# A change to a kernel

A Trainium2 kernel in raw Bass. Each change is traced through the code before it is run; then its result is given, and at the end why.

## The inputs

From the reference program:

~~~python
D_MODEL = 2048
BATCH = 1
SEQ = 256
DEPTH = 1
N_HEADS = 8
N_KV_HEADS = 2
HEAD_DIM = 128
ATTN_WIDTH = N_HEADS * HEAD_DIM
KV_WIDTH = N_KV_HEADS * HEAD_DIM
ROPE_THETA = 500000.0
ROPE_FRACTION = 4
IDX_HEADS = 16
IDX_DIM = 64
TOPK_MAX = 256
Q_BLOCK = 128
POOL_GROUPS = 4
POOL_WINDOWS = (2, 4, 8, 16)
POOL_WIDTH = D_MODEL - ATTN_WIDTH
POOL_GROUP_DIM = POOL_WIDTH // POOL_GROUPS
MIX_WIDTH = ATTN_WIDTH + POOL_WIDTH
N_EXPERT_GROUPS = 4
EXPERTS_PER_GROUP = 8
N_EXPERTS = N_EXPERT_GROUPS * EXPERTS_PER_GROUP
EXPERT_TOPK = 2
D_EXPERT = 512
NORM_EPS = 1e-6
PROJ_SPLITS = (ATTN_WIDTH, KV_WIDTH, KV_WIDTH, IDX_HEADS * IDX_DIM, IDX_DIM, IDX_HEADS, POOL_WIDTH)
PROJ_WIDTH = sum(PROJ_SPLITS)
DEPTH_2 = 2
BLOCK = 128
LRU_WIDTH = 1024
LRU_BLOCKS = 8
LRU_BLOCK_DIM = LRU_WIDTH // LRU_BLOCKS
CONV_WIDTH = 4
LRU_C = 8.0
SWA_Q_HEADS = 16
SWA_KV_HEADS = 2
SWA_HEAD_DIM = 64
SWA_GROUP = SWA_Q_HEADS // SWA_KV_HEADS
SWA_WIDTH = SWA_Q_HEADS * SWA_HEAD_DIM
WINDOW = 128
def setup_inputs(seed=0):
    out = dict(first_inputs(seed))
    for name, value in second_inputs(seed + 1).items():
        if name != "x":
            out[name + "_2"] = value
    return out
def setup_inputs(seed=0):
    import zlib
    import numpy as np
    out = dict(_drawn_inputs(seed))
    spreads = {}
    factors = {'norm1_g': 5.511,
     'q_norm_g': 8.0,
     'k_norm_g': 8.0,
     'pool_scale': 5.719,
     'norm2_g': 3.677,
     'l0_gate_x_b_2': 64.0,
     'l0_gate_a_b_2': 64.0,
     'l0_sinks_2': 7.796,
     'l1_q_norm_2': 8.0,
     'l1_kv_norm_2': 8.0,
     'l1_lambda_q1_2': 21.667,
     'l1_lambda_q2_2': 17.362,
     'l1_subln_2': 36.375,
     'l0_conv_b_2': 3.555}
    for name, (base, spread) in spreads.items():
        noise = np.random.default_rng([zlib.crc32(name.encode()), seed]).standard_normal(out[name].shape)
        drawn = base * np.exp(spread * noise) if base else spread * noise
        out[name] = __import__('jax').numpy.asarray(drawn.astype(out[name].dtype))
    for name, factor in factors.items():
        out[name] = (out[name] * factor).astype(out[name].dtype)
    return out
~~~

## The kernel

This version passes the check below. Parts that the changes do not touch are left out, as marked.

~~~python
from contextlib import ExitStack
import numpy as np
import concourse.bass as bass
from concourse import mybir
ALU = mybir.AluOpType
ACT = mybir.ActivationFunctionType
AX = mybir.AxisListType
F32 = mybir.dt.float32
F32R = mybir.dt.float32r
I32 = mybir.dt.int32
P = 128
D = 2048
S = 256
# ... lines 14 to 40 left out
CONST = {}
# ... lines 42 to 51 left out
def constants():
    t = np.zeros((P, NCONST), np.float32)
    def put(name, a):
        lo, n = CONST[name]
        t[:, lo:lo + n] = np.asarray(a, np.float32).reshape(P, n)
# ... lines 57 to 60 left out
    for n, (head, rd, theta) in enumerate(((128, 32, 500000.0), (64, 16, 500000.0), (64, 64, 10000.0))):
# ... lines 62 to 92 left out
LAST_OUT = ("wc", KD - 1)
FINAL = ((0, 4), (4, 4), (8, 4), (12, 2), (14, 2))
def evac_by(x):
    return "dve" if x[0] in ("bk", "p") or x == LAST_OUT else "act"
def sources(key, h):
    if key == ("bk",):
        return [((("bk", n)), h) for n in range(2)]
    if key == ("bv",):
        return [(("bv", 0, h), n) for n in range(2)]
# ... lines 102 to 104 left out
def gathered(key, i, out, src):
    if key == ("bk",):
        return (out.rearrange("p (k m) -> p k m", m=P)[:, :, 64 * i:64 * i + 64],
                src.rearrange("p (k m) -> p k m", m=P)[:, :, 0:64])
    if key == ("bv",):
# ... lines 110 to 115 left out
class Order:
    def __init__(self):
# ... lines 118 to 133 left out
        self.ahead = []
    def add(self, engine, *step):
        assert step not in self.at[engine], step
        self.steps[engine].append(step)
        self.at[engine][step] = len(self.steps[engine])
    def piece(self, key, h, floats, engine, *step):
# ... lines 140 to 142 left out
        self.pieces.append((self.units.index(key), h * floats, floats))
        self.freed_by.append((engine, step))
    def will_split_mix(self, name):
        self.ahead += [((name, n), h) for h in range(2) for n in range(2)]
        self.will_split([(name, n) for n in range(2, KD)])
    def will_split(self, keys):
        self.ahead += [(key, h) for key in keys for h in range(2)]
    def load(self, n=1, by="dve"):
        for key, h in self.ahead[:n]:
# ... lines 152 to 155 left out
            for unit, part in sources(key, h):
                self.halves[q].append(len(self.pieces))
                self.piece(unit, part, 6 * P if key[0] == "uq" else HALF, by, "lo", q)
            self.add("act", "hi", q)
            self.add(by, "lo", q)
            self.lo_by.append(by)
        del self.ahead[:n]
# ... lines 163 to 172 left out
    def mix_head(self, name, *groups):
# ... lines 174 to 179 left out
        self.split_mix(name, *groups)
        self.misc.append(("ssum", name))
    def proj(self, x, halves=None, post=None, loads=1, between=None, first=0):
# ... lines 183 to 185 left out
        for i, q in enumerate(halves):
            if i < first:
                continue
            step = ("proj", x) if i == len(halves) - 1 else ("part", x, i)
# ... lines 190 to 195 left out
        self.acc.append(("proj", x))
        self.add(evac_by(x), "evac", x)
        if x[0] in ("bs", "lx", "lg", "dk", "dg", "mg"):
# ... lines 199 to 201 left out
        if post == "res":
            if x != LAST_OUT:
                self.add("dve", "res", x)
            if x == ("wb", KD - 1):
                self.split_input(x)
            elif x[0] == "wb":
# ... lines 208 to 210 left out
            if x[0] == "wc":
# ... lines 212 to 225 left out
        if post == "res" and x[0] != "wp":
            if x[0] == "wo":
# ... lines 228 to 231 left out
    def add_squares(self, x):
        if x[1] and x != LAST_OUT:
            self.add("dve", "sqsum", x)
        if x == ("wb", KD - 1):
            self.lagged.append((1, self.sum_squares, x))
        elif x[1] == KD - 1 or x == ("wc", KD - 2):
# ... lines 238 to 243 left out
    def split_mix(self, name, *groups):
        for c in groups:
            self.add("act", "mh", name, c)
            self.add("dve", "ml", name, c)
# ... lines 248 to 255 left out
    def turn_values(self, x):
        self.add("pe", "bvT")
        self.misc.append(("bvT",))
        self.add("dve", "bvT")
# ... lines 260 to 288 left out
def ada_before(b):
    return b - 1 if b >= 8 and b > 8 else ADA_FIRST[ADA_FIRST.index(b) - 1] if b < 8 else ADA_FIRST[-1]
PAIRS = ("v", "dv")
def order_a():
# ... lines 293 to 329 left out
    o.will_split([("p", n) for n in range(8)])
# ... lines 331 to 352 left out
    rest = [(("k", 0), "nr"), (("k", 1), "nr"), (("v", 0), None), (("kw", 0), "r")]
    rest += [(("qi", n), "r") for n in range(8)] + [(("q", n), "q") for n in range(8)]
    for x, _ in rest:
        o.will_split([(*x, 0), (*x, 1)] if x[0] in PAIRS else [x])
    o.ahead += [(("wo", n), h) for h in range(2) for n in range(KD)]
# ... lines 358 to 380 left out
    for n in range(8):
        o.proj(("p", n), between=shifts, first=int(n == 0))
    idx = [(qt, c) for qt in range(2) for c in range(8)]
    pool_at = {x: (n // 2, n % 2) for n, x in enumerate([("kw", 0)] + [("qi", n) for n in range(7)])}
# ... lines 385 to 387 left out
    def index():
        i = idx.pop(0)
        o.add("pe", "idx", i)
        o.add("act", "evac", ("idx", i))
        o.add("dve", "idx", i)
    def halfway(x):
        calls = [0]
        def step():
# ... lines 396 to 398 left out
            if calls[0] == 1 and x[1]:
                index()
        return step if x[0] == "q" else (lambda: between(ADA_RATE[2])) if x[0] == "qi" else between
    for x, post in rest:
        o.proj(x, post=post, between=halfway(x))
# ... lines 404 to 411 left out
        if x[0] == "q" and x[1]:
            index()
        if x[0] == "q" and x[1] >= 4:
            topk(0, x[1] - 4)
    o.split_mix("wo", 2, 3)
    ada(*left.pop(0))
    index()
    while len(left) % 4:
        ada(*left.pop(0))
    index()
    assert not idx
# ... lines 423 to 426 left out
    for n in range(KD):
        o.proj(("wp", n), halves=[o.halves_of["wo", n][0]], post="res", between=after if 0 < n < 14 else None)
        if n == 0:
            o.add("dve", "qrms")
            o.add("act", "qsqrt")
            o.add("dve", "qrec")
        if n < 4:
            topk(1, n)
        if n in (2, 4, 6, 8):
            o.job(n // 2 - 1)
        if n == 13:
            o.split_mix("wo", 0)
            while len(left) % 4 or 23 - len(left) // 4 < 19:
                if len(left) % 4 == 0:
                    ada_t(23 - len(left) // 4)
                ada(*left.pop(0))
        if n == 14:
            o.split_mix("wo", 1)
            if ("adaT", 23 - len(left) // 4) not in o.at["pe"]:
                ada_t(23 - len(left) // 4)
            o.add("dve", "cols")
    o.drain()
    shared[0], owed[0] = False, 0.0
    o.misc.append(("ssum", "wo"))
    def last():
        between(ADA_RATE[4])
    for n in range(KD):
        o.proj(("wo", n), halves=[o.halves_of["wo", n][1]], post="res", between=last)
        if n == 2:
            o.add("pe", "shiftW")
            o.add("dve", "shiftW")
        if not left and ("adaT", 23) not in o.at["pe"]:
            ada_t(23)
            o.add("dve", "gt2rows")
            o.add("pe", "gt2rows")
            o.add("act", "gt2rows")
            o.add("dve", "clear", 0)
    assert not left
    o.drain()
    o.add("dve", "ssum", "wo")
    o.add("act", "sqrtn", "wo")
    o.add("dve", "logits")
    for tt in range(NT):
        for q in range(4):
            o.add("pe", "h2t", (tt, q))
            o.acc.append(("h2t", (tt, q)))
            o.add("act", "evac", ("h2t", (tt, q)))
    o.add("dve", "top")
    o.add("act", "pexp")
    o.add("pe", "cum")
    o.misc.append(("cum",))
    o.add("dve", "clear", 1)
    o.add("dve", "place")
    o.add("pe", "keep_busy")
    o.add("dve", "pick")
    o.add("pe", "gather")
    o.add("pe", "beforeT")
    o.misc.append(("beforeT",))
    o.add("dve", "weights")
    o.add("dve", "list")
# ... lines 487 to 496 stand in the diff
    ahead += [("dv", n, h) for n in range(4) for h in range(2)]
    ahead += [(name, n) for name in ("dg", "mg") for n in range(8)]
    ahead += [("uq", 4), ("uq", 5), ("uq", 0), ("uq", 1), ("ukv", 0), ("ukv", 1)]
    ahead += [("uq", 2), ("uq", 3)]
    o.will_split(ahead)
    o.ahead += [(("ukv", n), h) for h in range(2) for n in (2, 3)]
    o.will_split_mix("wc")
    o.load(4, by="pool")
    o.add("dve", "weigh_out")
    for m in range(8):
        o.add("pe", "scat", m)
        for c in chunks_of(m):
            o.add("act", "hh", "moe", c)
    for m in range(8):
        o.add("act", "sqm", m)
    split = [c for m in range(8) for c in chunks_of(m)]
    for m in range(8):
        o.add("dve", "res", ("moe", m))
        if m > 1:
            o.add("dve", "hl", "moe", split.pop(0))
# ... lines 517 to 523 stand in the diff
                o.add("dve", "sqsum", ("moe", m))
        if n == 1:
            o.add("pe", "ssm")
            o.add("dve", "ssum", "moe")
            o.add("act", "sqrtn", "moe")
        if n == 2:
            o.add("dve", "rstd", "moe")
        if n == 3:
            o.add("pe", "rcol")
            o.add("dve", "rcol")
    o.proj(("bk",))
    o.proj(("bv",))
    o.lagged.append((1, o.turn_values, ("bv",)))
    jobs = [("b", g, hh, qt) for g in range(2) for hh in range(2) for qt in range(2)]
    def lru_gates(p):
        for n in (2 * p, 2 * p + 1):
            o.add("pe", "lgate", n)
            if n % 2:
                o.acc.append(("lgate", n))
            o.add("act", "evac", ("lgate", n))
            o.add("dve", "lruA", n)
    def lru_decay(p):
        o.add("act", "lruB", p)
        o.add("dve", "lruC", p)
    def lru_scan(p):
# ... lines 549 to 571 stand in the diff
    for n in range(KD):
        o.proj(("wb", n), post="res", first=int(n < 2))
    o.misc.append(("ssum", "cq"))
    for n in range(6):
        o.proj(("cq", n))
        o.lagged.append((2, o.sum_squares, ("cq", n)))
        if n == 1:
            o.add("dve", "ssum", "wb")
            o.add("act", "sqrtn", "wb")
        if n == 2:
            o.add("dve", "rstd", "wb")
    o.drain()
    o.add("dve", "ssum", "cq")
    o.add("act", "sqrtn", "cq")
    o.misc.append(("ssum", "ckv"))
    for n in range(4):
        o.proj(("ckv", n))
        o.lagged.append((1, o.sum_squares, ("ckv", n)))
        if n == 0:
            o.add("dve", "cqn")
    o.drain()
    o.add("dve", "ssum", "ckv")
    o.add("act", "sqrtn", "ckv")
    o.add("dve", "ckvn")
    o.misc.append(("rcol2",))
    o.proj(("kr", 0), post="r")
    o.add("pe", "rcol2")
    o.add("dve", "rcol2")
    latent = [("cq", c) for c in range(6)] + [("ckv", c) for c in range(4)]
    for x in [(name, n) for name in ("dk", "dq") for n in range(8)]:
        o.proj(x)
        if latent:
            z = latent.pop(0)
            o.add("act", "ch", *z)
            o.add("dve", "cl", *z)
    for n in range(4):
        o.proj(("dv", n))
    djobs = [("d", p, qt) for p in range(4) for qt in range(2)]
    def dnorm_squares(p):
        o.add("act", "dsq", p)
    def dnorm_sums(p):
        o.add("pe", "dn", p)
        o.misc.append(("dn", p))
        o.add("dve", "dn", p)
    def dnorm_apply(p):
        o.add("act", "dsqrt", p)
        o.add("dve", "dfin", p)
    for k, x in enumerate([(name, n) for name in ("dg", "mg") for n in range(8)]):
        o.proj(x)
        if k % 2 == 0:
            j = djobs.pop(0)
            o.job(j)
            if j[2] == 1:
                o.lagged.append((5, dnorm_squares, j[1]))
                o.lagged.append((6, dnorm_sums, j[1]))
                o.lagged.append((7, dnorm_apply, j[1]))
        if x == ("mg", 0):
            o.add("act", "silu", "dg", 0, 8)
    mjobs = [("m", hg, qt) for hg in range(2) for qt in range(2)]
    def q_up(u):
        for h, c in enumerate((2 * u, 2 * u + 1)):
            o.proj(("qn", c) if c < 8 else ("qr", c - 8), halves=[o.halves_of["uq", u][h]],
                   post=None if c < 8 else "r")
    def kv_up(u):
        for c in (2 * u, 2 * u + 1):
            o.proj(("kn", c), halves=[o.halves_of["ukv", u][0]], loads=c % 2)
        o.proj(("vm", u), halves=[o.halves_of["ukv", u][1]])
    o.add("act", "silu", "mg", 0, 8)
# ... lines 640 to 648 left out
    for c in range(4, 8):
        o.proj(("kn", c), halves=[o.halves_of["ukv", c // 2][0]], loads=c % 2)
    o.job(mjobs[2])
    for u in (2, 3):
        o.proj(("vm", u), halves=[o.halves_of["ukv", u][1]])
    o.split_mix("wc", 2, 3)
    o.job(mjobs[3])
    o.mix_head("wc", 0, 1)
    for n in range(KD):
        o.proj(("wc", n), post="res", first=int(n < 2))
    o.drain()
    o.add("dve", "ssum", "wc")
    o.add("act", "sqrtn", "wc")
    o.add("dve", "rstd", "wc")
# ... lines 663 to 670 left out
def program(nc, t):
    with ExitStack() as ctx:
# ... lines 673 to 678 left out
        low = sb("low", [P, 48, S])
# ... lines 680 to 691 left out
        assert arena_kib == parts_kib + land_kib[0] + 12 and arena_kib >= 8 * SLOTS
# ... lines 693 to 703 left out
        HH0, HL0 = (nc.alloc_sbuf_tensor_at(f"{n}x", [P, KD, S], F32R, offset=low_at + 1024 * KD * i)
                    for i, n in enumerate(("HH", "HL")))
# ... lines 706 to 710 left out
        def W(a, n=1):
# ... lines 712 to 715 left out
            assert a + n <= 48
            return low[:, a:a + n, :]
        def K(name, lo=0, n=None):
            at, size = CONST[name]
            return cst[:, at + lo:at + lo + (size - lo if n is None else n)]
        def C(name, lo=0, n=None):
            at, size = COLS[name]
            return col[:, at + lo:at + lo + (size - lo if n is None else n)]
# ... lines 724 to 752 left out
        MIX_HI, MIX_LO = (26, 12, 30, 16), (8, 38, 34, 22)
# ... lines 754 to 766 left out
        rcol, rq = small[:, 202:204], small[:, 204:206]
# ... lines 768 to 801 left out
        def mix_split(k, name, c, n=1):
            if name == "wb":
                hi, lo = MIX_HI[c // 4] + c % 4, MIX_LO[c // 4] + c % 4
                return lowR[:, hi:hi + n, :], lowR[:, lo:lo + n, :]
            return HHs[k][:, c:c + n, :], HLs[k][:, c:c + n, :]
        def latent_split(name, c):
            hi = {"cq": (0, 1, 2, 3, 60, 61), "ckv": (62, 63, 51, None)}[name][c]
            hi = rotR[:, :] if hi is None else cosR[:, hi, :] if hi < 4 else highR[:, hi - 48, :]
            at = (cCQ if name == "cq" else cCKV) + c
            return hi, lowR[:, at, :] if at < 48 else highR[:, at - 48, :]
# ... lines 812 to 832 left out
        def _(sp):
            sp.dma_start(col[:, :], t["cols"]).then_inc(table_in, 16)
            sp.dma_start(cst[:, 0:P], t["const"][:, 0:P]).then_inc(table_in, 16)
            def stream(k, o, src, tiles=None):
                for p, (u, lo, floats) in enumerate(o.pieces):
# ... lines 838 to 841 left out
                    sp.dma_start(land[k][:, slot, 0:floats], src[u, :, lo:lo + floats]).then_inc(unit_in[k][slot], 16)
                    if k == 0 and p == 5:
                        sp.dma_start(X[:, :, :], t["xT"]).then_inc(x_in, 16)
                    if o.units[u] == ("p", 3) and lo:
                        sp.dma_start(WR.rearrange("p k n -> p (k n)"), t["w_route"]).then_inc(aux_in, 16)
                        sp.dma_start(cst[:, P:NCONST], t["const"][:, P:NCONST]).then_inc(rest_in, 16)
                    if o.units[u] == ("bs", 0) and lo:
# ... lines 849 to 851 left out
                    if o.units[u] == ("wi", 0) and lo:
                        sp.wait_ge(done[0]["pe"], A.at["pe"][("proj", ("p", 7))])
# ... lines 854 to 857 left out
            for s in early + list(range(4, SLOTS)):
# ... lines 859 to 862 left out
                elif s == 4:
                    sp.wait_ge(done[0]["pe"], max(A.at["pe"][("proj", ("wo", KD - 1))], A.at["pe"][("adaT", 23)]))
# ... lines 865 to 878 left out
            for g, (c, n) in enumerate(FINAL):
# ... lines 880 to 883 left out
        def _(pe):
            def needs(k, engine, o, *step):
                pe.wait_ge(done[k][engine], o.at[engine][step])
# ... lines 887 to 920 left out
            def attention(k, o, kind, j, jobs):
                n = jobs.index(j)
                qt, nk = qt_of(j), keys_of(j)
                q = slice(P * qt, P * qt + P)
                if kind == "S":
                    if n:
                        needs(k, "dve", o, "soft", jobs[n - 1])
# ... lines 928 to 963 left out
                if kind == "T":
# ... lines 965 to 968 left out
                    if n:
                        needs(k, "act", o, "pt", jobs[n - 1])
# ... lines 971 to 974 left out
                if kind == "O":
                    needs(k, "act", o, "pt", j)
                    if n:
                        needs(k, "dve", o, "out", jobs[n - 1])
# ... lines 979 to 990 left out
            def product(k, o, x, i, bank):
# ... lines 992 to 998 left out
                elif name == "vm":
                    q, rows, cols, wide = o.halves_of["ukv", n][1], range(6, 10), slice(0, HALF), True
                elif name in ("wp", "wo"):
                    h = int(name == "wo")
                    q, rows, cols, wide = o.halves_of["wo", n][h], range(8 - 8 * h, 16 - 8 * h), slice(0, HALF), False
# ... lines 1004 to 1006 left out
                else:
                    q, rows, cols, wide = o.halves_of[x][i], range(8 * i, 8 * i + 8), slice(0, HALF), False
                    if name in ("wb", "wc"):
                        rows = range(8 - 8 * i, 16 - 8 * i)
                    last = i == 1
                needs(k, o.lo_by[q], o, "lo", q)
# ... lines 1013 to 1015 left out
                elif name in ("qn", "qr", "kn", "vm"):
# ... lines 1017 to 1022 left out
                if x == ("bq", 0):
                    order = [c - rows[0] for m in range(4 * i, 4 * i + 4) for c in chunks_of(m)]
                terms = [(a, b, c, kk) for kk in order for a, b, c in ((wh, HH, 0), (wl, HH, 1), (wh, HL, 2))]
                normed = {("p", 0): "x0", ("k", 0): "x", ("bq", 0): "moe", ("cq", 0): "wb"}.get(x)
                for tt in range(NT if wide else 1):
                    for z, (w, h, term, kk) in enumerate(terms):
# ... lines 1029 to 1032 left out
                        if x in (("wp", 0), ("wo", 0), ("wb", 0), ("wc", 0)) and term == 0 and kk % 4 == 0:
                            needs(k, "dve", o, "ml", "wo" if name == "wp" else name, rows[kk] // 4)
# ... lines 1035 to 1041 left out
            READ = {"adaT": "adaT", "wiT": "wi", "ssx": "ssx", "nrm": "nrm", "rot": "rot", "cum": "place", "ssum": "ssum", "rcol": "rcol", "dn": "dn", "bvT": "bvT", "qss": "qrms", "beforeT": "list", "rcol2": "rcol2"}
            FIRST_SS = (("wb", KD - 1), ("cq", 0), ("ckv", 0))
            LAST = {"cq": 5, "ckv": 3}
            def run(k, o):
                jobs = jobs_of(o)
                nr = [s[1] for s in o.steps["pe"] if s[0] == "nrm"]
                idx = [s[1] for s in o.steps["pe"] if s[0] == "idx"]
                def bank_of(step):
                    n = o.acc.index(step)
                    if n >= 2:
                        prev = o.acc[n - 2]
                        x = prev[1] if prev[0] == "proj" else prev
                        needs(k, evac_by(x), o, "evac", x)
                    return acc[n % 2]
                def misc_free(item):
                    n = o.misc.index(item)
# ... lines 1058 to 1060 left out
                for step in o.steps["pe"]:
                    what = step[0]
                    if what in ("S", "T", "O"):
                        attention(k, o, what, step[1], jobs)
                        continue
                    if what in ("proj", "part"):
                        x = step[1]
                        i = step[2] if what == "part" else {"v": 3, "dv": 3, "qn": 0, "qr": 0, "kn": 0, "vm": 0, "wp": 0, "wo": 0}.get(x[0], 1)
                        product(k, o, x, i, bank_of(("proj", x)))
# ... lines 1070 to 1094 left out
                    elif what == "bvT":
                        misc_free(step)
                        needs(k, "act", o, "evac", ("bv",))
# ... lines 1098 to 1113 left out
                    elif what == "logit":
                        n = step[1]
                        if n == 0:
                            misc_free(("ssum", "wo"))
                        needs(k, "dve", o, "res", ("wo", n))
# ... lines 1119 to 1121 left out
                    elif what == "ss" and step[1][0] == "wo":
# ... lines 1123 to 1127 left out
                    elif what == "ss" and step[1][0] == "wc":
                        x = step[1]
                        first = x != LAST_OUT
                        if first:
                            misc_free(("ssum", "wc"))
# ... lines 1133 to 1140 left out
                    elif what == "rwide":
                        needs(k, "dve", o, "rstd", "wc")
                        for tt in range(NT):
                            mm = pe.matmul(psM[:, P * tt:P * tt + P], ones[:, :], W(dRT)[:, 0, P * tt:P * tt + P], start=True, stop=True)
                    elif what == "ss":
# ... lines 1146 to 1149 left out
                        if x[0] in ("wo", "wb"):
# ... lines 1151 to 1170 left out
                    elif what in ("rcol", "rcol2"):
                        misc_free(step)
                        needs(k, "dve", o, "rstd", "moe" if what == "rcol" else "wb")
# ... lines 1174 to 1180 left out
                    elif what == "nrm":
# ... lines 1182 to 1184 left out
                        mm = pe.matmul(psM[:, 0:S], ones[:, :], W(aSQ + nr.index(x) % 2)[:, 0, :], start=True, stop=True)
                    elif what == "rot":
                        x = step[1]
                        n = o.early.index(step) if step in o.early else None
# ... lines 1189 to 1199 left out
                    elif what == "idx":
# ... lines 1201 to 1203 left out
                        i = idx.index(step[1])
                        if i:
                            needs(k, "act", o, "evac", ("idx", idx[i - 1]))
                        nk = P * (qt + 1)
                        for half in range(2):
                            r = slice(64 * half, 64 * half + 64)
                            mm = pe.matmul(psS[:, 2 * half, 0:nk], W(aQI + c)[r, 0, P * qt:P * qt + P],
                                           W(aKI)[r, 0, 0:nk], start=True, stop=True, tile_position=(64 * half, 0))
                    elif what == "qss":
                        n = step[1]
                        if n == 0:
                            misc_free(("qss",))
                        needs(k, "act", o, "evac", ("q", n))
                        for tt in range(NT):
                            mm = pe.matmul(psM[:, 8 * tt + n:8 * tt + n + 1], W(aSQ + n % 2)[:, 0, P * tt:P * tt + P], ones[:, 0:1],
                                           start=True, stop=True, skip_group_check=True)
                    elif what == "pmm":
                        g, dc = step[1]
                        needs(k, "dve", o, "pool", g, 1)
                        if (g, dc) == (0, 0):
                            pe.wait_ge(aux_in, 32)
                        bank = bank_of(step)
                        for c in range(2):
                            mm = pe.matmul(bank[:, 0:S], PW[:, g, c, P * dc:P * dc + P], pooled(g)[:, c, :],
                                           start=(c == 0), stop=(c == 1))
                    elif what == "cum":
                        misc_free(step)
                        needs(k, "dve", o, "top")
                        tri = K("tri")
                        pe.matmul(psM[:, 0:32], tri, M_of(0), start=True, stop=True)
                        pe.matmul(psM[:, 32:64], ones[:, :], M_of(0), start=True, stop=False)
                        pe.matmul(psM[:, 32:64], tri, M_of(1), start=False, stop=True)
                        pe.matmul(psM[:, 64:96], ones[:, :], M_of(0), start=True, stop=False)
                        mm = pe.matmul(psM[:, 64:96], ones[:, :], M_of(1), start=False, stop=True)
                    elif what == "keep_busy":
                        for _ in range(9):
                            mm = pe.matmul(bankS[1][:, 0:S], ones[:, :], X[:, 0, :], start=True, stop=True)
                    elif what == "gather":
                        needs(k, "act", o, "evac", ("h2t", (1, 3)))
                        mm = gather(0)
                    elif what == "beforeT":
                        misc_free(step)
                        needs(k, "dve", o, "pick")
                        mm = pe.matmul(psM[0:1, 0:48], eid[:, 0:1], ident[:, 0:48], start=True, stop=True)
                    elif what == "h2t":
                        tt, q = step[1]
                        bank = bank_of(step)
                        needs(k, "dve", o, "res", ("wo", KD - 1))
                        for c in range(4):
                            mm = pe.transpose(bank[:, P * c:P * c + P], X[:, 4 * q + c, P * tt:P * tt + P], ident)
                    elif what == "lgate":
                        n = step[1]
                        if n == 0:
                            pe.wait_ge(aux_in, 48)
                        needs(k, "dve", o, "conv", n)
                        if n % 2:
                            bank = bank_of(step)
                        else:
                            bank = psM[:, :]
# ... lines 1263 to 1269 stand in the diff
                    elif what == "dn":
                        p = step[1]
                        misc_free(step)
                        needs(k, "act", o, "dsq", p)
                        mm = pe.matmul(psM[:, :], ones[:, :], W(cDS, 2)[:, :, :], start=True, stop=True)
                    else:
                        raise AssertionError(step)
                    mm.then_inc(done[k]["pe"], 1)
            pe.wait_ge(table_in, 32)
            run(0, A)
            gather_t(0)
            needs(0, "dve", A, "list")
            tiles = pe.value_load(sti[0:1, 48:49], min_val=1, max_val=MAX_TILES)
            with pe.Fori(0, tiles) as i:
                pe.wait_ge(moe["xg_ready"], i + 1)
                pe.wait_ge(moe["h_copied"], i * 2 + 1)
                for s in range(8):
                    pe.wait_ge(tile_in[s], i * 16 + 16)
                    for c in range(4):
                        k = 4 * (s % 4) + c
                        mm = pe.matmul(bH[s // 4][CAP * c:CAP * c + CAP, :], XG[:, k % 4, k // 4, :],
                                       ring[:, s, 512 * c:512 * c + 512], start=(s % 4 == 0), stop=(s % 4 == 3),
                                       tile_position=(0, CAP * c))
                    mm.then_inc(moe["w_used"], 1)
                    if s == 0:
                        pe.wait_ge(moe["oe_ready"], i + 1)
                        pe.wait_ge(moe["scj_ready"], i + 1)
                    pe.wait_ge(moe["y_added"], i * 8 + s + 1)
                    scatter(s).then_inc(moe["y_full"], 1)
                pe.wait_ge(moe["sct_copied"], i + 1)
                gather(i + 1).then_inc(moe["g_full"], 1)
                pe.wait_ge(moe["h_copied"], i * 2 + 3)
                pe.wait_ge(moe["at_ready"], i + 1)
                for b in range(2):
                    for c in range(4):
                        mm = pe.transpose(bHT[b][:, P * c:P * c + P], HS[:, b, P * c:P * c + P], ident)
                mm.then_inc(moe["ht_full"], 1)
                spread(i)
                pe.wait_ge(moe["y_added"], i * 8 + 10)
                gather_t(i + 1)
                pe.wait_ge(moe["at_ready"], i + 2)
                for s in range(8, 12):
                    pe.wait_ge(tile_in[s], i * 16 + 16)
                    for c in range(4):
                        mm = pe.matmul(bW2[CAP * c:CAP * c + CAP, :], AT[:, s - 8, :], ring[:, s, 512 * c:512 * c + 512],
                                       start=(s == 8), stop=(s == 11), tile_position=(0, CAP * c))
                    mm.then_inc(moe["w_used"], 1)
            run(1, BC)
        @block.scalar
        def _(act):
            link = [0]
            def then(ins):
                link[0] += 1
                ins.then_inc(act_link, 1)
                act.wait_ge(act_link, link[0])
            def run(k, o):
                jobs = jobs_of(o)
# ... lines 1327 to 1329 left out
                def needs(engine, *step):
                    act.wait_ge(done[k][engine], o.at[engine][step])
                def evac(x):
                    item = ("proj", x) if ("proj", x) in o.at["pe"] else (*x, 3) if x[0] == "ada" else x
                    bank = None if x[0] in ("ada", "idx") else psM if item not in o.acc else acc[o.acc.index(item) % 2]
# ... lines 1335 to 1356 left out
                    if name == "bv":
                        return act.activation(PTS[:, 0, 0:NT, :], a.rearrange("p (t s) -> p t s", t=NT), ACT.Copy)
                    if name == "dv":
                        needs("dve", "rcol2")
                        for tt in range(NT):
                            ins = act.activation(V_c[:, tt, 2 * n:2 * n + 2, :],
                                                 bank[:, S * tt:S * tt + S].rearrange("p (g d) -> p g d", d=P),
                                                 ACT.Copy, scale=rcol[:, tt:tt + 1])
                        return ins
                    if name in ("v", "vm"):
# ... lines 1367 to 1369 left out
                    if name == "idx":
                        qt, c = n
                        i = idx.index(n)
# ... lines 1373 to 1381 left out
                    if name in ("wp", "wo", "wb", "wc"):
# ... lines 1383 to 1386 left out
                        elif name == "wo":
                            needs("dve", "res", ("wp", n + KD - 2))
                        tm = W((aTM if k == 0 else dTM) + n % 2)[:, 0, :]
                        if name in ("wp", "wo"):
# ... lines 1391 to 1396 left out
                    if name == "bq":
                        return act.activation(W(bQ + n)[:, 0, :], a, ACT.Copy)
                    if name == "lx":
                        if n >= 2:
                            needs("dve", "conv", n - 2)
                        return act.activation(W(bLX + n % 2)[:, 0, :], a, ACT.Copy)
                    if name == "lg":
                        return act.activation(W(MIX + n)[:, 0, :], a, ACT.Copy)
                    if name in ("bs", "dg"):
                        if name == "dg" and n == 0:
                            needs("pe", "proj", ("wb", KD - 1))
                        return act.activation(W(MIX + 8 + n)[:, 0, :], a, ACT.Copy)
                    if name == "mg":
                        return act.activation(W(MIX + n)[:, 0, :], a, ACT.Copy)
                    if name == "lgate":
                        if n >= 2:
                            needs("dve", "lruE", n - 2)
                        act.activation(W(bGI + n % 2)[:, 0, :], a, ACT.Sigmoid, bias=C("gx_b", n, 1))
                        return act.activation(W(bGR + n % 2)[:, 0, :], bank[:, S:2 * S], ACT.Sigmoid, bias=C("ga_b", n, 1))
                    if name in ("cq", "ckv"):
                        if n >= 2:
                            needs("pe", "ss", (name, n - 2))
                        elif name == "cq":
                            needs("dve", "sqsum", ("wb", KD - 2 + n))
                        act.activation(W((cCQ if name == "cq" else cCKV) + n)[:, 0, :], a, ACT.Copy)
                        return act.activation(W(dSQ + n % 2)[:, 0, :], a, ACT.Square)
                    if name in ("dk", "dq"):
                        return act.activation(W((cDK if name == "dk" else cDQ) + n)[:, 0, :], a, ACT.Copy)
                    if name in ("qn", "kn"):
                        return act.activation(W((cQN if name == "qn" else cKN) + n)[:, 0, :], a, ACT.Copy)
                    raise AssertionError(x)
                for step in o.steps["act"]:
                    what = step[0]
                    if count:
                        act.wait_ge(done[k]["act"], count)
                    if what == "evac":
                        ins = evac(step[1])
                    elif what == "silu_c":
                        ins = act.activation(cs, C("c"), ACT.Silu)
                    elif what == "sqx":
                        if step[1]:
                            needs("pe", "ssx", 3)
                        act.wait_ge(x_in, 16)
                        ins = act.activation(SB.rearrange("p a b s -> p (a b) s"), X[:, 8 * step[1]:8 * step[1] + 8, :], ACT.Square)
                    elif what == "hi":
                        q = step[1]
                        if q >= PARTS:
                            needs("pe", *o.last_use[q - PARTS])
                        for i, p in enumerate(o.halves[q]):
                            n = o.pieces[p][2]
                            act.wait_ge(unit_in[k][p % LAND[k]], 16 * (p // LAND[k] + 1))
                            wh, src = gathered(o.keys[q], i, WHs[k][:, q % PARTS, 0:n], land[k][:, p % LAND[k], 0:n])
                            ins = act.activation(wh, src, ACT.Copy)
                    elif what == "hh":
                        _, name, c = step
                        if name == "x0":
                            act.wait_ge(x_in, 16)
                            needs("dve", "h1", c // 4)
                            ins = act.activation(HH0[:, c, :], X[:, c, :], ACT.Copy, scale=g1[:, c:c + 1])
                        elif name == "x":
                            needs("dve", "h", name, c)
# ... lines 1458 to 1463 stand in the diff
                        m = step[1]
                        needs("dve", "res", ("moe", m))
                        if m == 7:
                            act.activation(small[:, 201:202], ones[:, 0:1], ACT.Sqrt)
                        ins = act.activation(squares(m).rearrange("p (a s) -> p a s", s=S), moe_out(m), ACT.Square)
                    elif what == "gt2rows":
                        needs("pe", "gt2rows")
# ... lines 1471 to 1477 stand in the diff
                                   ("wb", 2): ("out", ("b", 0, 1, 1)), ("wb", 3): ("out", ("b", 1, 1, 1)),
                                   ("wc", 0): ("out", ("m", 0, 1)), ("wc", 1): ("out", ("m", 1, 1)),
                                   ("wc", 2): ("dfin", 1), ("wc", 3): ("dfin", 3)}.get((name, c))
                        if made_by:
                            needs("dve", *made_by)
                        ins = act.activation(mix_split(k, name, 4 * c, 4)[0], W(MIX + 4 * c, 4), ACT.Copy)
                    elif what == "ch":
                        _, name, c = step
                        if c == 0:
                            needs("dve", "cqn" if name == "cq" else "ckvn")
                        ins = act.activation(latent_split(name, c)[0], W((cCQ if name == "cq" else cCKV) + c)[:, 0, :], ACT.Copy)
                    elif what == "silu":
                        _, name, n, size = step
                        needs("pool", "rms", (name, n + size - 1))
                        z = W(MIX + n + (8 if name in ("bs", "dg") else 0), size)
                        ins = act.activation(z, z, ACT.Silu)
                    elif what == "sqrtx":
                        needs("dve", "ssx", 7)
                        ins = act.activation(W(aRT)[:, 0, :], W(aRT)[:, 0, :], ACT.Sqrt)
                    elif what == "sqrt":
                        needs("dve", "nrm", step[1])
                        ins = act.activation(W(aRT)[:, 0, :], W(aRT)[:, 0, :], ACT.Sqrt)
                    elif what == "qsqrt":
                        needs("dve", "qrms")
                        ins = act.activation(rqa, rqa, ACT.Sqrt)
                    elif what == "sqrtn":
                        needs("dve", "ssum", step[1])
                        name = step[1]
                        if name == "wb":
                            ins = act.activation(W(dRT)[:, 0, :], W(dV)[:, 0, :], ACT.Sqrt)
                        else:
                            r = rsum if name in ("wo", "wc") else W(dRQ if name in ("cq", "ckv") else dRT)[:, 0, :]
                            ins = act.activation(r, r, ACT.Sqrt)
                    elif what == "sq":
                        x = step[1]
                        n = x[1]
                        needs("dve", "evac" if x == LAST_OUT else "res", x)
                        sq = W((aSQ if k == 0 else dSQ) + n % 2)[:, 0, :]
                        if n == 0:
                            sq = W(aSA if k == 0 else dSA)[:, 0, :]
                        elif n >= 3:
                            needs("dve", "sqsum", (x[0], n - 2))
                        if n == KD - 2:
                            act.activation(small[:, 201:202], ones[:, 0:1], ACT.Sqrt)
                        ins = act.activation(sq, X[:, n, :], ACT.Square)
                    elif what == "gx":
                        n = step[1]
                        needs("dve", *(("evac", LAST_OUT) if n == KD - 1 else ("res", ("wc", n))))
                        ins = act.activation(W(MIX + n)[:, 0, :], X[:, n, :], ACT.Copy, scale=C("gain_f", n, 1))
                    elif what == "exp":
                        j = step[1]
                        n, nk = jobs.index(j), keys_of(j)
                        needs("dve", "soft", j)
                        st = jst[:, n % 2, :, :]
                        for h in range(4):
                            s = SB[:, n % 2, h, 0:nk]
                            ins = act.activation(s, s, ACT.Exp, bias=st[:, 1, h:h + 1], accum_out=st[:, 2, h:h + 1])
                        if k and j[0] == "b":
                            ins = act.activation(st[:, 3, :], st[:, 3, :], ACT.Exp)
                    elif what == "pt":
                        j = step[1]
                        n = jobs.index(j)
                        needs("pe", "T", j)
                        if n:
                            needs("pe", "O", jobs[n - 1])
# ... lines 1543 to 1607 left out
        def _(dve):
# ... lines 1609 to 1632 left out
            def run(k, o):
                jobs = jobs_of(o)
# ... lines 1635 to 1638 left out
                def needs(engine, *step):
                    dve.wait_ge(done[k][engine], o.at[engine][step])
                def softmax_head(j):
                    n, nk, qt = jobs.index(j), keys_of(j), qt_of(j)
# ... lines 1643 to 1645 left out
                    if n >= 2:
                        needs("pe", "T", jobs[n - 2])
# ... lines 1648 to 1672 left out
                def softmax_tail(j):
                    n, nk = jobs.index(j), keys_of(j)
# ... lines 1675 to 1694 left out
                def attention_out(j):
                    n, qt = jobs.index(j), qt_of(j)
# ... lines 1697 to 1712 left out
                for step in o.steps["dve"]:
# ... lines 1714 to 1728 left out
                    elif what == "lo":
                        q = step[1]
                        needs("act", "hi", q)
                        for i, p in enumerate(o.halves[q]):
# ... lines 1733 to 1750 left out
                    elif what == "ml":
                        _, name, c = step
                        needs("act", "mh", name, c)
                        hi, lo = mix_split(k, name, 4 * c, 4)
                        ins = dve.tensor_tensor(lo, W(MIX + 4 * c, 4), hi.bitcast(F32), ALU.subtract)
                    elif what == "cl":
                        _, name, c = step
                        needs("act", "ch", name, c)
                        hi, lo = latent_split(name, c)
                        ins = dve.tensor_tensor(lo, W((cCQ if name == "cq" else cCKV) + c)[:, 0, :], hi.bitcast(F32), ALU.subtract)
# ... lines 1761 to 1781 left out
                    elif what == "bvT":
                        needs("pe", "bvT")
                        for tt in range(NT):
                            v = psM[:, P * tt:P * tt + P].rearrange("p (g d) -> p g d", g=2)
                            ins = dve.tensor_scalar(V_b[:, tt, :, :].rearrange("p g (r d) -> p g r d", r=2),
                                                    v[:, :, None, :].to_broadcast([P, 2, 2, 64]), rcol[:, tt:tt + 1], None, ALU.mult)
# ... lines 1788 to 1802 left out
                    elif what == "rot":
# ... lines 1804 to 1807 left out
                        if step in o.early and not o.early.index(step):
# ... lines 1809 to 1818 left out
                    elif what == "idx":
# ... lines 1820 to 1823 left out
                        for h in range(2):
                            at = 16 * qt + 2 * c + h
                            ins = dve.scalar_tensor_tensor(out=sc, in0=W(aRL + 2 * (idx.index(step[1]) % 2) + h)[:, 0, 0:nk],
# ... lines 1827 to 1899 left out
                    elif what == "ssum":
# ... lines 1901 to 1903 left out
                        if name in ("wo", "wc"):
                            at = 72 if name == "wo" else 0
# ... lines 1906 to 1909 left out
                        elif name == "wb":
# ... lines 1911 to 1922 left out
                    elif what in ("rcol", "rcol2"):
                        needs("pe", what)
                        dve.tensor_copy(rcol, psM[:, 0:2])
                        ins = dve.tensor_scalar(rq, psM[:, 0:2], 64 ** -0.5, None, ALU.mult)
                    elif what == "evac":
                        x = step[1]
                        name, n = x if len(x) > 1 else (x[0], 0)
                        needs("pe", "proj", x)
                        bank = acc[o.acc.index(("proj", x)) % 2]
# ... lines 1932 to 1936 left out
                        if name == "wc":
# ... lines 1938 to 1945 left out
                    elif what == "rstd":
                        needs("act", "sqrtn", step[1])
                        if step[1] == "wc":
# ... lines 1949 to 1977 left out
                    elif what == "logits":
                        needs("act", "sqrtn", "wo")
# ... lines 1980 to 1983 left out
                    elif what == "top":
# ... lines 1985 to 1997 left out
                        for kk, one in enumerate((oh1, oh2)):
# ... lines 1999 to 2082 left out
                    elif what == "conv":
                        n = step[1]
                        needs("pool", "rms", ("lx", n))
# ... lines 2086 to 2093 left out
                    elif what == "lruA":
                        n = step[1]
                        needs("act", "evac", ("lgate", n))
# ... lines 2097 to 2110 left out
                    elif what == "lmul":
                        g = step[1]
                        needs("act", "silu", "lg", 4 * g, 4)
# ... lines 2114 to 2188 left out
        def _(pool):
            def needs(engine, *step):
                pool.wait_ge(done[1][engine], BC.at[engine][step])
            for count, (what, x) in enumerate(BC.steps["pool"]):
                if count:
                    pool.wait_ge(done[1]["pool"], count)
                if what == "lo":
                    p, = BC.halves[x]
                    n = BC.pieces[p][2]
                    needs("act", "hi", x)
                    ins = pool.tensor_tensor(WLs[1][:, x % PARTS, 0:n], land[1][:, p % LAND[1], 0:n],
                                             WHs[1][:, x % PARTS, 0:n].bitcast(F32), ALU.subtract)
                elif what == "rms":
                    name, n = x
                    needs("dve", "rstd", "wb" if name in ("dk", "dg", "mg") else "moe")
                    needs("act", "evac", x)
                    z = W({"bs": MIX + 8 + n, "lx": bLX + n % 2, "lg": MIX + n,
# ... lines 2206 to 2213 left out
def _stream(order, part):
    out = np.zeros((len(order.units), P, UNIT), np.float32)
    for u, key in enumerate(order.units):
# ... lines 2217 to 2219 left out
def kernel(**inputs):
# ... lines 2221 to 2225 left out
    off_b = {"lx": 0, "lg": 1024, "bq": 2048, "bk": 3072, "bv": 3200, "bs": 3328}
# ... lines 2227 to 2233 left out
    def part_a(key):
# ... lines 2235 to 2238 left out
        if name == "wo":
# ... lines 2240 to 2247 left out
    def part_bc(key):
        name, n = key[0], key[1]
        if name in ("bv", "dv"):
# ... lines 2251 to 2253 left out
            at = off_b["bv"]
            return _unit(np.concatenate([twice(e_in[rows, at:at + 64]), twice(e_in[rows, at + 64:at + 128])], axis=1))
        if name == "bk":
# ... lines 2257 to 2259 left out
        if name == "wb":
            return _unit(np.roll(a["l0_w_out_2"][:, P * n:P * n + P], D // 2, 0))
        if name == "wc":
# ... lines 2263 to 2306 left out
~~~

## The check

Each version is built for the chip and then run in the instruction-level simulator with its race detector on. The run must end, and the outputs must be finite and agree with the reference within bounds. A version can fail by a data race, a semaphore race, a deadlock, NaN or inf, wrong values, a read of memory that it has not written, or a refusal by the build. The simulator fills memory that was never written with NaN and refuses most reads of bytes that still belong to an earlier tile.

## Change 1, to the kernel above

~~~diff
--- before.py
+++ after.py
@@ -487,10 +487,9 @@
     return o
 def order_bc():
     o = Order()
-    ahead = [("bq", n) for n in range(8)] + [("bk",), ("bv",)]
-    rest = [(name, n) for name in ("bs", "lx", "lg") for n in range(8)]
-    ahead += rest
-    o.will_split(ahead)
+    rest = [(name, n) for name, lo, hi in (("bs", 0, 4), ("lx", 0, 4), ("bq", 4, 8), ("lx", 4, 8), ("bs", 4, 8), ("lg", 0, 8))
+            for n in range(lo, hi)]
+    o.will_split([("bq", n) for n in range(4)] + [("bk",), ("bv",)] + rest)
     o.will_split_mix("wb")
     ahead = [("cq", n) for n in range(6)] + [("ckv", n) for n in range(4)] + [("kr", 0)]
     ahead += [(name, n) for name in ("dk", "dq") for n in range(8)]
@@ -517,7 +516,7 @@
     for c in split:
         o.add("dve", "hl", "moe", c)
     o.misc += [("ssum", "moe"), ("rcol",)]
-    for n in range(8):
+    for n in range(4):
         o.proj(("bq", n))
         if n == 0:
             for m in range(1, 8):
@@ -549,23 +548,29 @@
         o.add("act", "lruD", p)
         for n in (2 * p, 2 * p + 1):
             o.add("dve", "lruE", n)
-    for k, x in enumerate(rest):
+    starts = [("bs", 1), ("bs", 3), ("lx", 1), ("lx", 3), ("lx", 7), ("bs", 5), ("bs", 7), ("lg", 1)]
+    gates = [("lx", 3), ("bq", 6), ("lx", 6), ("bs", 5)]
+    for x in rest:
         o.proj(x)
-        if k >= 5 and k % 2 and jobs:
+        if x in starts:
             o.job(jobs.pop(0))
-        if x == ("bs", 7):
-            o.add("act", "silu", "bs", 0, 8)
+        if x in (("bs", 3), ("bs", 7)):
+            o.add("act", "silu", "bs", x[1] - 3, 4)
         if x[0] == "lx":
             o.add("dve", "conv", x[1])
-        if k in (11, 14, 17, 20):
-            p = (k - 11) // 3
+        if x in gates:
+            p = gates.index(x)
             lru_gates(p)
             o.lagged.append((1, lru_decay, p))
             o.lagged.append((2, lru_scan, p))
         if x == ("lg", 3):
             o.add("act", "silu", "lg", 0, 4)
             o.add("dve", "lmul", 0)
-    o.split_mix("wb", 2, 3, 0)
+        if x == ("lg", 4):
+            o.split_mix("wb", 2)
+        if x == ("lg", 6):
+            o.split_mix("wb", 3, 0)
+    assert not jobs
     o.add("act", "silu", "lg", 4, 4)
     o.add("dve", "lmul", 1)
     o.mix_head("wb", 1)
@@ -1263,7 +1268,7 @@
                             if n:
                                 needs(k, "act", o, "evac", ("lgate", n - 2))
                             else:
-                                needs(k, "dve", o, "rcol")
+                                needs(k, "dve", o, "bvT")
                         for g in range(2):
                             mm = pe.matmul(bank[:, S * g:S * g + S], GW[:, g, n, :], W(bY + n)[:, 0, :],
                                            start=True, stop=True)
@@ -1458,6 +1463,8 @@
                             ins = act.activation(HHs[k][:, c, :], W(aHT + c % 2)[:, 0, :], ACT.Identity, bias=sh1[:, c:c + 1])
                         else:
                             needs("dve", "res", (name, 4 * (c // 8) + c % 4 if name == "moe" else c))
+                            if name == "wb" and c == 0:
+                                needs("pe", "proj", ("lg", 7))
                             ins = act.activation(HHs[k][:, c, :], X[:, c, :], ACT.Copy,
                                                  scale=C("gain0" if name == "moe" else "gain1", c, 1))
                     elif what == "sqm":
@@ -1471,7 +1478,11 @@
                         ins = act.activation(GB, bankO, ACT.Copy)
                     elif what == "mh":
                         _, name, c = step
-                        needs("pe", "proj", {"wo": ("q", 7), "wb": ("lg", 7), "wc": ("vm", 3)}[name])
+                        if name == "wb":
+                            needs("pe", "lgate", 7)
+                            needs("pe", "S", ("b", 1, 1, 1))
+                        else:
+                            needs("pe", "proj", ("q", 7) if name == "wo" else ("vm", 3))
                         if name == "wo" and c == 2:
                             needs("pe", "pmm", (3, 1))
                         made_by = {("wo", 0): ("out", 2), ("wo", 1): ("out", 3), ("wb", 0): ("lmul", 0), ("wb", 1): ("lmul", 1),
~~~

### Trace

1. The hunks, in order.
 - `order_bc` head: the stream order becomes bq 0-3, bk, bv, bs 0-3, lx 0-3, bq 4-7, lx 4-7, bs 4-7, lg 0-7. Touches units, halves and landing slots.
 - `for n in range(4)`: only bq 0-3 are projected before bk and bv.
 - Main loop: `starts` places eight jobs, `gates` places four LRU pairs, silu of bs becomes two steps of 4, and the `wb` groups 2, 3, 0 are split earlier. Touches W(MIX..), bLX, bGI/bGR and MIX_HI/MIX_LO.
 - PE `lgate` 0: the psM wait moves from `rcol` to `bvT`.
 - ACT `hh` for wb, c == 0: gains a wait on proj lg 7 (HH).
 - ACT `mh` for wb: waits for `lgate` 7 and `S` of job (1,1,1) in place of proj lg 7.

2. Stream order. Does consumption match the list? Projections run bq 0-3, then `o.proj(("bk",))` and `o.proj(("bv",))`, then `rest` in its own order. `will_split` receives exactly that order, with 4 + 2 + 28 keys. The total is unchanged (8+2+24 = 34), so no key is missing or repeated. The SP trigger at `("bs", 0) and lo` now comes earlier than before, ahead of lx 3 where lgate 0 needs `aux_in` 48. This closes.

3. The `range(4)` loop. Its printed inner steps use n = 0, 1, 2, 3, and all four still occur. `rcol` is added at n == 3, after that projection. `bk` is evacuated by DVE (`evac_by`), after `rcol` on the same queue. Pool `rms` for bs waits for `rstd` of moe, added at n == 2. This closes.

4. Does each job have its queries? Jobs are (g,hh,qt). Jobs 0-3 have g = 0 and start at bs 1, bs 3, lx 1, lx 3. Jobs 4-7 have g = 1 and start at lx 7, bs 5, bs 7, lg 1. With 16 heads of 64, a group of 8 heads takes four 128-wide chunks, so g = 0 uses bQ 0-3 and g = 1 uses bQ 4-7. bq 7 is projected before lx 4, so job 4 at lx 7 comes after it. Eight starts match eight jobs, so `assert not jobs` holds.

5. LRU pairs. Pair 0 comes at lx 3 (conv 0, 1 done), pair 1 at bq 6 (conv 2, 3 done), pair 2 at lx 6 (conv 4, 5 done) and pair 3 at bs 5 (conv 6, 7 done). At lx the conv is added before the gates test. `lgate` evac for n >= 2 waits for `lruE` n - 2, with decay and scan lagged 1 and 2. The nearest pairs, lx 3 and bq 6, lie three projections apart, so the scan of pair 0 is emitted before the gates of pair 1. For lx, evac n >= 2 waits for conv n - 2. This closes.

6. psM. `bvT` is lagged by 1 after bv, so it is issued near bs 0. lgate 0 is at lx 3 and waits for DVE `bvT`, which reads psM and comes after `rcol` in the DVE queue. Later even gates wait for evac of lgate n - 2. The new wait is the later one, so it strengthens the order. The bank is safe on the printed lines.

7. `mh` and HH. MIX_HI gives group 2 slots 30-33, group 3 16-19 and group 0 26-29. The new waits name the last reader of GW (lgate 7) and the last reader of bQ (S of job 7). HH is overwritten by `hh` for wb, and c == 0 now waits for proj lg 7; ACT waits on its own count at every step, so later c follow. Group 0 also waits for `lmul` 0. The slot numbers of GW and bQ are in left-out lines, so the alias map cannot be checked further.

8. Does `mh` for group 3 at lg 6 wait for something emitted later? It needs `out` of job 7, started at lg 1, five projections earlier. The old code started job 7 at k = 19 (lg 3) and split group 3 directly after lg 7, four projections later. `split_mix` adds `mh` and `ml` together, so an `out` emitted after `ml` would have been a cycle; the passing version therefore has `out` emitted within four projections. Five is enough. Group 2 at lg 4 needs job 3, long finished. This closes.

9. Silu of bs against `out`. `made_by` shows that `out` of b jobs produces MIX+8..15, which is where evac of bs and `silu` put the gate. `out` for g = 1 must thus follow silu of bs 4-7, the in-place update of slots MIX+12..15.
 - Old: job 0 at k = 5, silu at k = 7; `out` had to come after two projections.
 - New, jobs 0-3: job 0 at bs 1, silu of bs 0-3 at bs 3, again two projections.
 - New, job 4: starts at lx 7. Then come bs 4, 5, 6, 7, and silu of bs 4-7 is added only after bs 7, four projections on.

10. Is job 4's `out` emitted before that silu? By step 8 it is emitted within four projections, so no later than during bs 7, while the silu is added after `o.proj(x)` returns for bs 7. So `out` of job 4 stands in the DVE queue with its PE and ACT partners emitted ahead of the silu. The order in the passing code came either from the queue positions or from a wait inside `attention_out`, which is left out. A literal wait on `("silu", "bs", 0, 8)` would no longer find its key, and the diff changes no such line.

11. The consequence if only queue position orders them: DVE `out` of job 4 touches MIX+12 and MIX+13, while Pool `rms` rewrites them and ACT silu waits only for `("bs", 7)` of Pool. No printed line makes ACT or Pool wait for that `out`. The page on the architecture in the Trainium skill states that engines run in parallel and synchronize only through semaphores, so these accesses would be unordered.

12. Weighing. Steps 2 to 8 close. The open place is job 4 at lx 7 against the silu at bs 7, whose deciding wait is in left-out `attention_out`. If that function finds its silu step generically, the version passes; otherwise an unordered access to MIX+12..13 is met first, ahead of any value comparison. The forecast leans to a race, with passing close behind.

Verdict before the run: it fails with a data race (chance of passing: 45 in 100).

### Result

The version failed with a data race.

~~~text
RaceCondition: Single-core race (core 0)
READ(low) without proper synchronization with prior op WRITE(low) which is Pool instruction #22, but this READ is only synchronized with Pool instructions through #21.
Prior Instruction I-18787 :  PL TensorTensor wait:S[act_done1]>=116 out=[dt.float32@low_set+3072:[[12288, 128], [1, 256]]] in=[dt.float32@low_set+3072:[[12288, 128], [1, 256]], dt.float32@high_bc_60_set+2560:[[5120, 128], [1, 256]]] op=AluOpType.mult  update:S[pool_done1]++1
Current Instruction I-17381 : DVE TensorTensor wait:S[pe_done1]>=87 out=[dt.float32@low_set+3072:[[12288, 64], [256, 2], [1, 128]]] in=[dt.float32@psO_set:[[512, 64], [1, 256]], dt.float32@low_set+3072:[[12288, 64], [256, 2], [1, 128]]] op=AluOpType.mult 
~~~

## Trying a fix

Step 11 found this: element offset 3072 is slot 12 of `low`, where Pool #22 writes bs 4's `rms` and DVE's `out` of job 4 reads the gate unsynchronized. A repair must start g = 1 jobs as late before their silu as jobs 0-3, and delay the `wb` splits accordingly.

~~~diff
--- before.py
+++ after.py
@@ -549,5 +549,5 @@
         for n in (2 * p, 2 * p + 1):
             o.add("dve", "lruE", n)
-    starts = [("bs", 1), ("bs", 3), ("lx", 1), ("lx", 3), ("lx", 7), ("bs", 5), ("bs", 7), ("lg", 1)]
+    starts = [("bs", 1), ("bs", 3), ("lx", 1), ("lx", 3), ("bs", 5), ("bs", 7), ("lg", 1), ("lg", 3)]
     gates = [("lx", 3), ("bq", 6), ("lx", 6), ("bs", 5)]
     for x in rest:
@@ -567,7 +567,7 @@
             o.add("act", "silu", "lg", 0, 4)
             o.add("dve", "lmul", 0)
-        if x == ("lg", 4):
+        if x == ("lg", 5):
             o.split_mix("wb", 2)
-        if x == ("lg", 6):
+        if x == ("lg", 7):
             o.split_mix("wb", 3, 0)
     assert not jobs
~~~

Job 4 now starts two projections before its silu, as job 0 does, so its `pt` likely follows that silu in the ACT queue and `out` inherits the order through PE's `O`. Job 7 returns to lg 3 with group 3 split after lg 7, the distance that passed before. Group 2 at lg 5 needs `S` of job 7, likely emitted by then. A hidden alias among the slots left out remains the main risk. Chance of passing: 77 in 100.

The patched version passed the check.

The run confirms that the later `starts` remove the reported race; the patched version was not run on a chip. The patch cures the fault. It gives up the g = 1 start at lx 7 and one projection of each early split, which puts groups 3 and 0 back after lg 7, where they stood before change 1. Both halves of the "must" are unproven: no run tried a wait on the silu in place of later starts, and none kept the splits of change 1 with these starts. The patch adds no wait, so the order rests on where the jobs are placed. That `pt` follows silu and `S` precedes the group 2 split was guessed from left-out lines.

## Why change 1 failed

The rule comes from the skill page: accesses by different engines are ordered only through semaphores. Before the change, g = 1 jobs started at k = 13 or later, after the silu of all eight bs and Pool's `rms` of them, so earlier waits covered the gates. Change 1 starts job 4 at lx 7, before bs 4 is projected, and its `out` is synchronized with Pool only through the instruction before bs 4's `rms`.

A chip would be harmed (not run): DVE, Pool and ACT run in parallel, and the gate could be taken before `rms` or `silu`.

The trace in hindsight. Steps 9 to 11 decided it, and they hold. Recounted: job 7 of the old code at k = 19 is lg 3, four projections before the group 3 split, so the bound in step 8 holds; lx 7 to bs 7 is also four. Step 8 did not weigh that the `mh` of group 2 also waits for `S` of job 7.

The result settles the doubt in steps 10 and 12: `attention_out` holds no wait that covers these gates. Steps 2, 7 and 10 rested on left-out lines: the DMAs behind `aux_in`, the slots of GW and bQ, and `attention_out`. The other changed waits stand unchanged in the patched version. The runs showed no second fault.

To carry over. When a reordering moves a producer of a buffer later or a consumer earlier, list the wait that orders each consumer after the producing engine's step, including waits it got only because a later step on that producer's queue had been waited for.
